# A change to a kernel

A Trainium2 kernel in Tile. Each change is traced through the code before it is run; then its result is given, and at the end why.

## The inputs

From the reference program:

~~~python
D_MODEL = 1024
BATCH = 1
SEQ = 512
DEPTH = 1
MEM_LEN = 256
MOBA_HEADS = 8
MOBA_HEAD_DIM = 64
MOBA_BLOCK = 256
MOBA_TOPK = 3
FOX_HEADS = 8
FOX_HEAD_DIM = 64
MEM_HEADS = 4
MEM_HEAD_DIM = 128
Q_BLOCK = 128
ROPE_THETA = 500000.0
ROPE_FRACTION_DIV = 4
N_BRANCHES = 3
D_FF = ((-((-8 * D_MODEL) // 3)) + 255) // 256 * 256
NORM_EPS = 1e-6
MOBA_WIDTH = MOBA_HEADS * MOBA_HEAD_DIM
FOX_WIDTH = FOX_HEADS * FOX_HEAD_DIM
MEM_WIDTH = MEM_HEADS * MEM_HEAD_DIM
IN_SIZES = (MOBA_WIDTH,) * 3 + (FOX_WIDTH,) * 3 + (FOX_HEADS, MEM_WIDTH) + (D_MODEL,) * N_BRANCHES
D_IN = sum(IN_SIZES)
kernel_name = "hybrid_moba_fox_memory_layer"
_drawn_inputs = setup_inputs
def setup_inputs(seed: int = 0) -> dict:
    key = jax.random.key(seed)
    ks = jax.random.split(key, 24)
    L = DEPTH
    def normal(k, shape, scale):
        return jax.random.normal(k, shape, jnp.float32) * scale
    def gain(k, shape):
        return 1.0 + 0.1 * jax.random.normal(k, shape, jnp.float32)
    return {
        "x": normal(ks[0], (BATCH, SEQ, D_MODEL), 1.0),
        "mem": normal(ks[1], (BATCH, MEM_LEN, D_MODEL), 1.0),
        "g_mix": gain(ks[2], (L, D_MODEL)),
        "w_in": normal(ks[3], (L, D_MODEL, D_IN), D_MODEL ** -0.5),
        "b_forget": 4.0 + 0.5 * jax.random.normal(ks[4], (L, FOX_HEADS), jnp.float32),
        "g_q_moba": gain(ks[5], (L, MOBA_HEAD_DIM)),
        "g_k_moba": gain(ks[6], (L, MOBA_HEAD_DIM)),
        "g_q_fox": gain(ks[7], (L, FOX_HEAD_DIM)),
        "g_k_fox": gain(ks[8], (L, FOX_HEAD_DIM)),
        "g_q_mem": gain(ks[9], (L, MEM_HEAD_DIM)),
        "g_k_mem": gain(ks[10], (L, MEM_HEAD_DIM)),
        "g_mem": gain(ks[11], (L, D_MODEL)),
        "w_mem_kv": normal(ks[12], (L, D_MODEL, 2 * MEM_WIDTH), D_MODEL ** -0.5),
        "w_br_moba": normal(ks[13], (L, MOBA_WIDTH, D_MODEL), MOBA_WIDTH ** -0.5),
        "w_br_fox": normal(ks[14], (L, FOX_WIDTH, D_MODEL), FOX_WIDTH ** -0.5),
        "w_br_mem": normal(ks[15], (L, MEM_WIDTH, D_MODEL), MEM_WIDTH ** -0.5),
        "w_out": normal(ks[16], (L, D_MODEL, D_MODEL), D_MODEL ** -0.5),
        "g_ffn": gain(ks[17], (L, D_MODEL)),
        "w_gate": normal(ks[18], (L, D_MODEL, D_FF), D_MODEL ** -0.5),
        "w_up": normal(ks[19], (L, D_MODEL, D_FF), D_MODEL ** -0.5),
        "w_down": normal(ks[20], (L, D_FF, D_MODEL), D_FF ** -0.5),
    }
def setup_inputs(seed=0):
    import zlib
    import numpy as np
    out = dict(_drawn_inputs(seed))
    spreads = {}
    factors = {'g_q_moba': 5.983,
     'g_k_moba': 5.891,
     'g_q_fox': 4.584,
     'g_k_fox': 4.977,
     'g_q_mem': 8.0,
     'g_k_mem': 8.0,
     'g_mem': 6.234}
    for name, (base, spread) in spreads.items():
        noise = np.random.default_rng([zlib.crc32(name.encode()), seed]).standard_normal(out[name].shape)
        drawn = base * np.exp(spread * noise) if base else spread * noise
        out[name] = jnp.asarray(drawn.astype(out[name].dtype))
    for name, factor in factors.items():
        out[name] = (out[name] * factor).astype(out[name].dtype)
    return out
~~~

## The kernel

This version passes the check below.

~~~python
from collections import deque
from contextlib import ExitStack
import numpy as np
import concourse.bass as bass
import concourse.tile as tile
from concourse import mybir
from concourse._compat import with_exitstack
from concourse.masks import make_identity
F32 = mybir.dt.float32
F32R = mybir.dt.float32r
AF = mybir.ActivationFunctionType
OP = mybir.AluOpType
AX = mybir.AxisListType
P = 128
S = 512
NT = S // P
M = 256
MT = M // P
D = 1024
KD = D // P
DFF = 2816
KF = DFF // P
EPS = 1e-6
BIG = 1e30
SLOT = 1056
NSLOT = 47
Q_M, K_M, V_M, Q_F, K_F, V_F, Q_C, A_M, A_F, A_C = (
    0, 512, 1024, 1536, 2048, 2560, 3080, 3592, 4616, 5640)
PASSES = ((0, 0), (0, 1), (1, 0))
def f32(ap):
    return ap.bitcast(F32)
@with_exitstack
def hybrid_layer(ctx, tc, rope, x, mem, g_mix, w_in, b_forget, g_q_moba, g_k_moba, g_q_fox,
                 g_k_fox, g_q_mem, g_k_mem, g_mem, w_mem_kv, w_br_moba, w_br_fox, w_br_mem,
                 w_out, g_ffn, w_gate, w_up, w_down, out):
    nc = tc.nc
    act, dve, pool, pe = nc.scalar, nc.vector, nc.gpsimd, nc.tensor
    consts = ctx.enter_context(tc.tile_pool(name="consts", bufs=1))
    U = ctx.enter_context(tc.tile_pool(name="u", bufs=1))
    small = ctx.enter_context(tc.tile_pool(name="small", bufs=6))
    psum = ctx.enter_context(tc.tile_pool(name="psum", bufs=1, space=bass.MemoryType.PSUM))
    dram = ctx.enter_context(tc.tile_pool(name="dram", bufs=1, space=bass.MemoryType.DRAM))
    ctx.enter_context(tc.manual_schedule())
    def slot(name, dt=F32):
        return U.tile([P, SLOT], dt, name=name, tag="u", bufs=NSLOT)
    table = [None]
    def use_table(name):
        if table[0] != name:
            act.preload_act_table_set(name)
            table[0] = name
    halves = {}
    def half_slot(name):
        t = halves.pop(name, None)
        if t is not None:
            return t[:, 512:1024]
        halves[name] = t = slot(name)
        return t[:, :512]
    BANKS = {"m": 3, "a": 5}
    def bank(tag):
        return psum.tile([P, 512], F32, name="ps_" + tag, tag=tag, bufs=BANKS[tag])
    def sm(name, w, bufs=6):
        return small.tile([P, w], F32, name=name, tag=name, bufs=bufs)
    def dsrc(t, offset, pattern):
        return bass.AP(tensor=t.tensor, offset=t.offset + offset, ap=pattern)
    pieces = []
    def plan_cols(w, rows, ncols, col, width):
        for k in range(0, rows // P, 4):
            pieces.append((dsrc(w, k * P * ncols + col, [[ncols, P], [P * ncols, 4], [1, width]]),
                           4, width))
    DIN = w_in.shape[2]
    for c in (0, 256):
        plan_cols(w_mem_kv, D, 1024, c, 256)
    for c in (512, 768):
        plan_cols(w_mem_kv, D, 1024, c, 256)
    for c in (0, 256):
        plan_cols(w_in, D, DIN, Q_C + c, 256)
    def plan_gates(a, wb, chunks):
        for c in chunks:
            plan_cols(w_in, D, DIN, a + 256 * c, 256)
            plan_cols(wb, 512, D, 256 * c, 256)
    for b in (K_M, Q_M, V_M):
        plan_cols(w_in, D, DIN, b, 256)
    plan_gates(A_C, w_br_mem, (0, 1))
    for b in (K_M, Q_M, V_M):
        plan_cols(w_in, D, DIN, b + 256, 256)
    plan_gates(A_C, w_br_mem, (2, 3))
    plan_cols(w_in, D, DIN, V_F + 256, 264)
    plan_cols(w_in, D, DIN, K_F + 256, 256)
    plan_cols(w_in, D, DIN, Q_F + 256, 256)
    plan_gates(A_M, w_br_moba, (0, 1))
    for b in (K_F, Q_F, V_F):
        plan_cols(w_in, D, DIN, b, 256)
    plan_gates(A_M, w_br_moba, (2, 3))
    plan_gates(A_F, w_br_fox, (0, 1, 2, 3))
    for c in range(0, D, 256):
        plan_cols(w_out, D, D, c, 256)
    for c in range(0, DFF, 256):
        plan_cols(w_gate, D, DFF, c, 256)
        plan_cols(w_up, D, DFF, c, 256)
    for k in range(KF):
        pieces.append((dsrc(w_down, k * P * D, [[D, P], [1, D]]), 1, D))
    raws, split = {}, {}
    st = {"load": 0, "split": 0, "take": 0}
    RAW_AHEAD = 3
    def load_next():
        i = st["load"]
        if i >= len(pieces):
            return
        src, nk, w = pieces[i]
        r = slot("w_raw")
        dst = r[:, :nk * w] if nk == 1 else r[:, :nk * w].rearrange("p (k c) -> p k c", k=nk)
        nc.sync.dma_start(dst, src)
        raws[i] = r
        st["load"] += 1
    def split_next():
        i = st["split"]
        if i >= len(pieces):
            return
        _, nk, w = pieces[i]
        n = nk * w
        if i not in split:
            split[i] = slot("w_hi", F32R), slot("w_lo", F32R)
            c = slice(0, n // 2)
        else:
            c = slice(n // 2, n)
        r, (hi, lo) = raws[i], split[i]
        act.activation(hi[:, c], r[:, c], AF.Copy)
        pend.append(lambda: dve.tensor_tensor(lo[:, c], r[:, c], f32(hi[:, c]), op=OP.subtract))
        if c.start:
            run_pend()
            raws.pop(i)
            split[i] = tuple(t[:, :n].rearrange("p (k c) -> p k c", k=nk) for t in (hi, lo))
            st["split"] += 1
            load_next()
    def take(n):
        while st["split"] < st["take"] + n:
            split_next()
        run_pend()
        got = [split.pop(st["take"] + j) for j in range(n)]
        st["take"] += n
        return got
    side = deque()
    deferred = []
    pace = {"credit": 0.0, "ns": 0, "n": 0}
    QUANTUM = 1300
    AHEAD = 2
    pend = []
    def run_pend():
        for fn in pend:
            fn()
        pend.clear()
    def run_due():
        due = [d for d in deferred if d[0] <= 1]
        deferred[:] = [[d[0] - 1, d[1]] for d in deferred if d[0] > 1]
        for d in due:
            d[1]()
    def tick():
        if st["split"] < st["take"] + AHEAD:
            split_next()
        run_due()
        if side:
            pace["credit"] += side[0][0]
            while pace["credit"] >= 1 and side:
                pace["credit"] -= 1
                side.popleft()[1]()
        if not side:
            pace["credit"] = 0.0
        run_pend()
    def mm(ps, lhsT, rhs, n, start, stop):
        if pace["ns"] >= QUANTUM:
            pace["ns"] = 0
            tick()
        pe.matmul(ps, lhsT, rhs, start=start, stop=stop)
        pace["ns"] += n * 0.42
    def flush_side():
        while side:
            side.popleft()[1]()
            run_pend()
            run_due()
            run_pend()
        for _ in range(2):
            run_due()
            run_pend()
    def beside(steps, rate):
        side.extend((rate, fn) for fn in steps)
    def later(n, fn):
        deferred.append([n, fn])
    def evac_split(hi, lo, src, scale=None, late=False):
        if scale is None:
            act.activation(hi, src, AF.Copy)
            def low():
                dve.tensor_tensor(lo, src, f32(hi), op=OP.subtract)
        else:
            act.activation(hi, src, AF.Copy, scale=scale)
            def low():
                dve.scalar_tensor_tensor(lo, src, scale, f32(hi), op0=OP.mult, op1=OP.subtract)
        if late:
            pend.append(low)
        else:
            low()
    def rsqrt(ss, inv_n, w, delay=None, rows=None, nh=1, out=None):
        v, y0, a, r = sm("rv", 16), sm("ry", 16), sm("ra", 16), sm("rr", 16)
        v, y0, a = v[:, :w], y0[:, :w], a[:, :w]
        r = r[:, :w] if out is None else out
        def by_rows(o, i):
            o3, i3 = (q.rearrange("p (t h) -> p t h", h=nh) for q in (o, i))
            dve.tensor_tensor(o3, i3, rows[:, :, None].to_broadcast([P, w // nh, nh]), op=OP.mult)
        def variance():
            if rows is not None:
                by_rows(ss, ss)
                by_rows(ss, ss)
            dve.tensor_scalar(v, ss, inv_n, EPS, op0=OP.mult, op1=OP.add)
        def estimate():
            use_table("natural_log_exp_and_others")
            act.activation(a, v, AF.Ln)
            act.activation(y0, a, AF.Exp, scale=-0.5)
        def newton():
            dve.tensor_tensor(a, y0, y0, op=OP.mult)
            dve.scalar_tensor_tensor(a, a, -0.5, v, op0=OP.mult, op1=OP.mult)
            dve.scalar_tensor_tensor(r, a, 1.5, y0, op0=OP.add, op1=OP.mult)
            if rows is not None:
                by_rows(r, r)
        for n, stage in enumerate((variance, estimate, newton)):
            if delay is None:
                stage()
            else:
                later(delay + n, stage)
        return r
    use_table("natural_log_exp_and_others")
    grow_mem = consts.tile([8, P], F32, name="grow_mem")
    nc.scalar.dma_start(grow_mem, g_mem.rearrange("o (k p) -> (o k) p", p=P))
    mem_h, x_t = [], []
    def load_mem(half):
        r = slot("mem_h")
        v = r[:, :1024].rearrange("p (t d) -> p t d", t=MT)
        nc.sync.dma_start(v, mem[0, :, half * 512:(half + 1) * 512].rearrange("(t p) d -> p t d", p=P))
        mem_h.append(v)
    def load_x():
        r = slot("x_t")
        t = len(x_t)
        nc.sync.dma_start(r[:, :D], x[0, t * P:(t + 1) * P, :])
        x_t.append(r)
    load_mem(0)
    load_next()
    load_mem(1)
    for _ in range(3):
        load_next()
    load_x()
    ident = consts.tile([P, P], F32, name="ident")
    make_identity(nc, ident)
    NG = 22
    GMIX, GFFN, GQF, GQM, GQC, GKF, GKM, GKC = 0, 8, 16, 17, 18, 19, 20, 21
    grow = consts.tile([NG, P], F32, name="grow")
    for _ in range(3):
        load_x()
    nc.gpsimd.dma_start(grow[0:8], g_mix.rearrange("o (k p) -> (o k) p", p=P))
    nc.gpsimd.dma_start(grow[8:16], g_ffn.rearrange("o (k p) -> (o k) p", p=P))
    for r, g in ((GQF, g_q_fox), (GQM, g_q_moba), (GKF, g_k_fox), (GKM, g_k_moba)):
        nc.gpsimd.dma_start(grow[r:r + 1].rearrange("o (a d) -> o a d", a=2),
                            dsrc(g, 0, [[64, 1], [0, 2], [1, 64]]))
    nc.gpsimd.dma_start(grow[GQC:GQC + 1], g_q_mem)
    nc.gpsimd.dma_start(grow[GKC:GKC + 1], g_k_mem)
    rope_t = consts.tile([P, NT, 32], F32, name="rope_t")
    nc.gpsimd.dma_start(rope_t, rope)
    grot = consts.tile([P, 2, 16], F32, name="grot")
    nc.gpsimd.dma_start(grot[:, 0], dsrc(g_q_moba, 0, [[0, P], [1, 16]]))
    nc.gpsimd.dma_start(grot[:, 1], dsrc(g_k_moba, 0, [[0, P], [1, 16]]))
    bfor = consts.tile([P, 8], F32, name="bfor")
    nc.gpsimd.dma_start(bfor, dsrc(b_forget, 0, [[0, P], [1, 8]]))
    mz = consts.tile([P, 512], F32, name="mz")
    pool.memset(mz, 0.0)
    pool.affine_select(mz[:, 384:512], mz[:, 384:512], pattern=[[-1, P]], compare_op=OP.is_ge,
                       fill=BIG, base=0, channel_multiplier=1)
    gcol_mem = consts.tile([P, 8], F32, name="gcol_mem")
    gcol = consts.tile([P, NG], F32, name="gcol")
    cg = consts.tile([P, 2, NT, 16], F32, name="cg")
    sg = consts.tile([P, 2, NT, 16], F32, name="sg")
    tp = bank("a")
    pe.transpose(tp[:, :8], grow_mem, ident[:8, :8])
    dve.tensor_copy(gcol_mem, tp[:, :8])
    mhT = []
    def turn_mem(half):
        banks = [bank("a"), bank("a")]
        mslots = [slot("mhT", F32R) for _ in range(2)]
        for b in range(2):
            for kk in range(2):
                for t in range(MT):
                    k = 2 * b + kk
                    pe.transpose(banks[b][:, kk * 256 + t * P:kk * 256 + (t + 1) * P],
                                 mem_h[half][:, t, k * P:(k + 1) * P], ident)
        for kk in range(2):
            for b in range(2):
                k = 4 * half + 2 * b + kk
                hi, lo = (mslots[b][:, kk * 512 + o:kk * 512 + o + 256] for o in (0, 256))
                evac_split(hi, lo, banks[b][:, kk * 256:(kk + 1) * 256], gcol_mem[:, k:k + 1])
        for b in range(2):
            for kk in range(2):
                mhT.append(tuple(mslots[b][:, kk * 512 + o:kk * 512 + o + 256] for o in (0, 256)))
    ssp, ssm = sm("ssp", 4, 1), sm("ssm", 2, 1)
    def mem_square(t, half):
        act.activation(half_slot("sqm"), mem_h[half][:, t, :], AF.Square,
                       accum_out=ssp[:, 2 * t + half:2 * t + half + 1])
    def small_gains():
        tg = bank("a")
        pe.transpose(tg[:, :NG], grow, ident[:NG, :NG])
        dve.tensor_copy(gcol, tg[:, :NG])
        for a in (0, 64):
            dve.memset(gcol[a:a + 16, GQM:GQM + 1], 1.0)
            dve.memset(gcol[a:a + 16, GKM:GKM + 1], 1.0)
        dve.tensor_scalar(gcol[:, GQF:GQM + 1], gcol[:, GQF:GQM + 1], -(64.0 ** -0.5), None, op0=OP.mult)
        dve.tensor_scalar(gcol[:, GQC:GQC + 1], gcol[:, GQC:GQC + 1], -(128.0 ** -0.5), None, op0=OP.mult)
        for j in range(2):
            g = grot[:, j:j + 1, :].to_broadcast([P, NT, 16])
            pool.tensor_tensor(cg[:, j], rope_t[:, :, 0:16], g, op=OP.mult)
            for a in (0, 8):
                g8 = grot[:, j:j + 1, 8 - a:16 - a].to_broadcast([P, NT, 8])
                pool.tensor_tensor(sg[:, j, :, a:a + 8], rope_t[:, :, 16 + a:24 + a], g8, op=OP.mult)
    def tok_group(lhs, t, W, n, tag="m"):
        ps = bank(tag)
        nk = len(lhs)
        for k in range(nk):
            for a, b in PASSES:
                mm(ps[:, :n], lhs[k][a][:, t * P:(t + 1) * P], W[k // 4][b][:, k % 4, :n], n,
                   (k == 0 and (a, b) == PASSES[0]), (k == nk - 1 and (a, b) == PASSES[-1]))
        return ps
    def mem_groups():
        ps = [bank("m"), bank("m")]
        for half in range(2):
            W = take(1)[0]
            for t in range(MT):
                for k in range(4 * half, 4 * half + 4):
                    for a, b in PASSES:
                        mm(ps[t][:, :256], mhT[k][a][:, t * P:(t + 1) * P], W[b][:, k % 4, :], 256,
                           (k == 0 and (a, b) == PASSES[0]), (k == KD - 1 and (a, b) == PASSES[-1]))
        return ps
    def head_chunk(lhs, ntok, d, kind, gc, dst, blk0, lag=9, pre=None, rows=None):
        if lhs is not None:
            W = take(2)
        nh = 256 // d
        raw = slot("raw")
        ss = sm("ss", 16, 4)
        for t in range(ntok):
            ps = tok_group(lhs, t, W, 256) if lhs is not None else pre[t]
            r = raw[:, t * 256:(t + 1) * 256]
            act.activation(r, ps[:, :256], AF.Copy)
            sq = small.tile([P, 256], F32, name="sq", tag="sq", bufs=2)
            act.activation(sq, r, AF.Square)
            pend.append(lambda t=t, sq=sq: dve.tensor_reduce(
                ss[:, t * nh:(t + 1) * nh], sq.rearrange("p (h d) -> p h d", h=nh),
                axis=AX.X, op=OP.add))
            if t == ntok - 1:
                w = ntok * nh
                e = 2 if rows is None else lag - 5
                rs = rsqrt(ss[:, :w], 1.0 / d, w, e, rows=rows, nh=nh)
                def norm(t0, t1):
                    n = (t1 - t0) * nh
                    r3 = raw[:, t0 * 256:t1 * 256].rearrange("p (g d) -> p g d", d=d)
                    pool.tensor_tensor(r3, r3, rs[:, t0 * nh:t1 * nh, None].to_broadcast([P, n, d]),
                                       op=OP.mult)
                def rotate():
                    j = 0 if gc == GQM else 1
                    r4 = raw[:, :ntok * 256].rearrange("p (t h d) -> p t h d", t=ntok, h=nh)
                    tmp = small.tile([P, ntok, nh, 16], F32, name="rtmp", tag="rtmp", bufs=2)
                    for a in (0, 8):
                        pool.tensor_tensor(
                            tmp[:, :, :, a:a + 8], r4[:, :, :, 8 - a:16 - a],
                            sg[:, j, :, None, a:a + 8].to_broadcast([P, ntok, nh, 8]), op=OP.mult)
                    pool.tensor_tensor(r4[:, :, :, :16], r4[:, :, :, :16],
                                       cg[:, j, :, None, :].to_broadcast([P, ntok, nh, 16]), op=OP.mult)
                    pool.tensor_tensor(r4[:, :, :, :16], r4[:, :, :, :16], tmp, op=OP.add)
                later(e + 3, lambda: norm(0, 2))
                if ntok == NT:
                    later(e + 4, lambda: norm(2, 4))
                if kind == "rope":
                    later(e + 5, rotate)
                def turn_pair(blk):
                    tb = bank("a")
                    for tt in range(ntok):
                        pe.transpose(tb[:, tt * P:(tt + 1) * P],
                                     raw[:, tt * 256 + blk * P:tt * 256 + (blk + 1) * P], ident)
                    g = gcol[:, gc:gc + 1]
                    if gc in (GQM, GQF):
                        o = slot("qT", F32R)
                        dst[blk0 + blk] = o
                        o2 = [(o[:, 0:512], o[:, 0:512]), (o[:, 512:1024], o[:, 512:1024])]
                    else:
                        ks = [slot("kT", F32R), slot("kT", F32R)]
                        dst[blk0 + blk] = ks
                        o2 = [(k[:, 0:512], k[:, 512:1024]) for k in ks]
                    for h, (hi, lo) in enumerate(o2):
                        r = slice(64 * h, 64 * h + 64)
                        act.activation(hi[r], tb[r], AF.Copy, scale=g[r])
                    for h, (hi, lo) in enumerate(o2):
                        r = slice(64 * h, 64 * h + 64)
                        q = slice(64 - 64 * h, 128 - 64 * h)
                        dve.scalar_tensor_tensor(lo[q if gc in (GQM, GQF) else r], tb[r], g[r],
                                                 f32(hi[r]), op0=OP.mult, op1=OP.subtract)
                    if gc not in (GQM, GQF):
                        def double():
                            nc.gpsimd.dma_start(ks[0][64:128, :1024], ks[0][0:64, :1024])
                            nc.gpsimd.dma_start(ks[1][0:64, :1024], ks[1][64:128, :1024])
                        later(1, double)
                def turn(blk):
                    if d == 64:
                        return turn_pair(blk)
                    tb = bank("a")
                    w = ntok * P
                    for tt in range(ntok):
                        pe.transpose(tb[:, tt * P:(tt + 1) * P],
                                     raw[:, tt * 256 + blk * P:tt * 256 + (blk + 1) * P], ident)
                    o = slot("qkT", F32R)
                    evac_split(o[:, :w], o[:, w:2 * w], tb[:, :w], gcol[:, gc:gc + 1])
                    dst[blk0 + blk] = (o[:, :w], o[:, w:2 * w])
                later(lag, lambda: turn(0))
                later(lag + 1, lambda: turn(1))
    QC, KC, VC = {}, {}, {}
    QM, KM, VM = {}, {}, {}
    QF, KF_, VF = {}, {}, {}
    hT = []
    ssx = sm("ssx", NT, 1)
    def square_x(t):
        act.activation(slot("junk")[:, :D], x_t[t][:, :D], AF.Square, accum_out=ssx[:, t:t + 1])
    def scale_x(t):
        r = rsx[t // 2][:, t % 2:t % 2 + 1]
        e = pool if t < 2 else dve
        e.tensor_scalar(x_t[t][:, :D], x_t[t][:, :D], r, 1.0, op0=OP.mult, op1=OP.mult)
    rsx = {}
    def rms_x(half):
        rsx[half] = rsqrt(ssx[:, 2 * half:2 * half + 2], 1.0 / D, 2, 1)
        later(4, lambda: scale_x(2 * half))
        later(4, lambda: scale_x(2 * half + 1))
    def turn_x(k):
        tb = bank("a")
        for t in range(NT):
            pe.transpose(tb[:, t * P:(t + 1) * P], x_t[t][:, k * P:(k + 1) * P], ident)
        o = slot("hT", F32R)
        evac_split(o[:, :512], o[:, 512:1024], tb, gcol[:, GMIX + k:GMIX + k + 1])
        hT.append((o[:, :512], o[:, 512:1024]))
    def idle():
        pass
    rs_mem = sm("rsm", MT, 1)
    def rms_mem():
        dve.tensor_reduce(ssm, ssp.rearrange("p (t a) -> p t a", a=2), axis=AX.X, op=OP.add)
        rsqrt(ssm, 1.0 / D, 2, 1, out=rs_mem)
    def both(f, *args):
        return lambda: [f(*a) for a in args]
    def last_square(t):
        square_x(t)
        rms_x(t // 2)
    beside([both(mem_square, (0, 0), (1, 0)), both(mem_square, (0, 1), (1, 1)), rms_mem, lambda: square_x(0), lambda: last_square(1), small_gains, lambda: square_x(2), lambda: last_square(3), idle, idle, idle, idle] + [both(turn_x, (k,), (k + 1,)) for k in range(0, KD, 2)], 1.0)
    split_next()
    split_next()
    turn_mem(0)
    turn_mem(1)
    for c in range(2):
        pre = mem_groups()
        head_chunk(None, MT, 128, "plain", GKC, KC, 2 * c, lag=10, pre=pre, rows=rs_mem)
    vslots = [slot("memv", F32R) for _ in range(MT)]
    for c in range(2):
        pre = mem_groups()
        for t in range(MT):
            ps = pre[t]
            hi, lo = (vslots[t][:, o + c * 256:o + (c + 1) * 256] for o in (0, 512))
            evac_split(hi, lo, ps[:, :256], rs_mem[:, t:t + 1])
    flush_side()
    for c in range(2):
        head_chunk(hT, NT, 128, "plain", GQC, QC, 2 * c)
    YC, YM, YF = {}, {}, {}
    def mem_attention():
        state = {}
        def scores(h, u):
            ps = bank("a")
            for i2 in range(2):
                i = 2 * u + i2
                for a, b in PASSES:
                    pe.matmul(ps[:, i2 * 256:(i2 + 1) * 256], QC[h][a][:, i * P:(i + 1) * P],
                              KC[h][b], start=(a, b) == PASSES[0], stop=(a, b) == PASSES[-1])
            state["s", h, u] = ps
        def softmax(h, u):
            ps = state.pop(("s", h, u))
            pt = half_slot("p_t")
            mn, sume, rc = sm("mn", 2), sm("se", 2), sm("rc", 2)
            dve.tensor_reduce(mn, ps.rearrange("p (a b) -> p a b", a=2), axis=AX.X, op=OP.min)
            state["p", h, u] = pt, ps, mn, sume, rc
        def exps(h, u):
            pt, ps, mn, sume, rc = state["p", h, u]
            for i2 in range(2):
                act.activation(pt[:, i2 * 256:(i2 + 1) * 256], ps[:, i2 * 256:(i2 + 1) * 256], AF.Exp,
                               scale=-1.0, bias=mn[:, i2:i2 + 1], accum_out=sume[:, i2:i2 + 1])
            def scale():
                dve.reciprocal(rc, sume)
                for i2 in range(2):
                    c = slice(i2 * 256, (i2 + 1) * 256)
                    pool.tensor_scalar(pt[:, c], pt[:, c], rc[:, i2:i2 + 1], 1.0, op0=OP.mult,
                                       op1=OP.mult)
            later(1, scale)
        def turn(h, u):
            if u == 0:
                state["t", h] = slot("memph", F32R), slot("mempl", F32R)
            pt = state.pop(("p", h, u))[0]
            tb = bank("a")
            for j in range(2):
                for i2 in range(2):
                    pe.transpose(tb[:, j * 256 + i2 * P:j * 256 + (i2 + 1) * P],
                                 pt[:, i2 * 256 + j * P:i2 * 256 + (j + 1) * P], ident)
            hi, lo = (t[:, :1024].rearrange("p (j q) -> p j q", j=2)[:, :, u * 256:(u + 1) * 256]
                      for t in state["t", h])
            evac_split(hi, lo, tb.rearrange("p (j q) -> p j q", j=2), late=True)
        def values(h):
            PT = state.pop(("t", h))
            yb = bank("a")
            for j in range(2):
                for a, b in PASSES:
                    pe.matmul(yb, vslots[j][:, a * 512 + h * P:a * 512 + (h + 1) * P],
                              PT[b][:, j * 512:(j + 1) * 512],
                              start=(j == 0 and (a, b) == PASSES[0]),
                              stop=(j == 1 and (a, b) == PASSES[-1]))
            o = slot("yT", F32R)
            evac_split(o[:, :512], o[:, 512:1024], yb, late=True)
            YC[h] = (o[:, :512], o[:, 512:1024])
        units = [(h, u) for h in range(4) for u in range(2)]
        steps = []
        for n in range(len(units) + 4):
            def step(n=n):
                if n < len(units):
                    scores(*units[n])
                    softmax(*units[n])
                if 0 <= n - 4 < len(units) and units[n - 4][1] == 1:
                    values(units[n - 4][0])
                if 0 <= n - 2 < len(units):
                    turn(*units[n - 2])
                if n < len(units):
                    exps(*units[n])
            steps.append(step)
        return steps
    def attention(pairs, Q, K, V, Y, bias):
        state = {}
        def scores(p, s, i):
            nk = (i + 1) * P
            n = max(256, nk)
            ps = bank("a")
            for b in range(2):
                pe.matmul(ps[:, :n], Q[p][:, s * 512 + i * P:s * 512 + (i + 1) * P],
                          K[p][s][:, b * 512:b * 512 + n], start=b == 0, stop=b == 1)
            state["s", p, s, i] = ps
        def softmax(p, s, i):
            nk = (i + 1) * P
            ps = state.pop(("s", p, s, i))
            pt = half_slot("p_t")
            mn, sume, rc = sm("mn", 2), sm("se", 2), sm("rc", 2)
            mn, sume, rc = mn[:, :1], sume[:, :1], rc[:, :1]
            if bias is None:
                dve.tensor_tensor_reduce(pt[:, :nk], ps[:, :nk], mz[:, 384 - i * P:512], op0=OP.add,
                                         op1=OP.min, scale=1.0, scalar=3e38, accum_out=mn)
            else:
                cb = bias[2 * p + s]
                first = 3e38
                if i:
                    m0 = sm("m0", 1)
                    dve.tensor_tensor_reduce(pt[:, :i * P], ps[:, :i * P], cb[:, :i * P], op0=OP.add,
                                             op1=OP.min, scale=1.0, scalar=3e38, accum_out=m0)
                    first = m0
                dve.tensor_tensor_reduce(pt[:, i * P:nk], ps[:, i * P:nk],
                                         cb[:, 512 + i * P:512 + nk], op0=OP.add, op1=OP.min,
                                         scale=1.0, scalar=first, accum_out=mn)
            state["p", p, s, i] = pt, mn, sume, rc
        def exps(p, s, i):
            nk = (i + 1) * P
            pt, mn, sume, rc = state["p", p, s, i]
            act.activation(pt[:, :nk], pt[:, :nk], AF.Exp, scale=-1.0, bias=mn, accum_out=sume)
            def scale():
                dve.reciprocal(rc, sume)
                pool.tensor_scalar(pt[:, :nk], pt[:, :nk], rc, 1.0, op0=OP.mult, op1=OP.mult)
            later(1, scale)
        def turn(p, s, i):
            half = i // 2
            if i % 2 == 0:
                if half == 0:
                    t = slot("pt0", F32R)[:, :1024].rearrange("p (a j q) -> p a j q", a=2, j=2)
                    state["t", p, s, half] = t[:, 0], t[:, 1]
                else:
                    state["t", p, s, half] = tuple(
                        slot("pt1", F32R)[:, :1024].rearrange("p (j q) -> p j q", j=4)
                        for _ in range(2))
                for t in state["t", p, s, half]:
                    pool.memset(f32(t[:, i + 1, 0:P]), 0.0)
            pt = state.pop(("p", p, s, i))[0]
            tb = bank("a")
            for j in range(i + 1):
                pe.transpose(tb[:, j * P:(j + 1) * P], pt[:, j * P:(j + 1) * P], ident)
            o = (i % 2) * P
            hi, lo = (t[:, :i + 1, o:o + P] for t in state["t", p, s, half])
            evac_split(hi, lo, tb[:, :(i + 1) * P].rearrange("p (j q) -> p j q", q=P), late=True)
        def values(p, s, half):
            PT = state.pop(("t", p, s, half))
            nj = 2 * half + 2
            yb = bank("a")
            for j in range(nj):
                for b in range(2):
                    pe.matmul(yb[:, :256], V[p][:, j, 2 * s:2 * s + 2, :], PT[b][:, j, :],
                              start=(j == 0 and b == 0), stop=(j == nj - 1 and b == 1))
            if (s, half) == (0, 0):
                state["y", p] = half_slot("y32")
            y32 = state["y", p]
            own, oth = slice(64 * s, 64 * s + 64), slice(64 - 64 * s, 128 - 64 * s)
            c = slice(half * 256, half * 256 + 256)
            act.activation(y32[own, c], yb[oth, :256], AF.Copy)
            pend.append(lambda: dve.tensor_tensor(y32[own, c], yb[own, :256], y32[own, c], op=OP.add))
            if (s, half) == (1, 1):
                def finish():
                    o = slot("yT", F32R)
                    evac_split(o[:, :512], o[:, 512:1024], y32, late=True)
                    Y[p] = (o[:, :512], o[:, 512:1024])
                later(1, finish)
                state.pop(("y", p))
        units = [(p, s, 2 * half + e) for p in pairs for half in range(2) for s in range(2)
                 for e in range(2)]
        LAG = 4
        steps = []
        for n in range(len(units) + LAG + 2):
            def step(n=n):
                if n < len(units):
                    scores(*units[n])
                    softmax(*units[n])
                m = n - LAG - 2
                if 0 <= m < len(units) and units[m][2] % 2 == 1:
                    p, s, i = units[m]
                    values(p, s, i // 2)
                m += 2
                if 0 <= m < len(units):
                    turn(*units[m])
                if n < len(units):
                    exps(*units[n])
            steps.append(step)
        return steps
    def v_chunk(V, pairs, n=256, extra=None):
        W = take(2)
        for p in pairs:
            V[p] = slot("v", F32R)[:, :1024].rearrange("p (j s d) -> p j s d", j=4, s=4)
        for t in range(NT):
            ps = tok_group(hT, t, W, n)
            for a, p in enumerate(pairs):
                src = ps[:, a * P:(a + 1) * P].rearrange("p (s d) -> p s d", s=2)
                evac_split(V[p][:, t, 0:4:3, :], V[p][:, t, 1:3, :], src, late=True)
            if extra is not None:
                extra(t, ps)
    acc, mg = {}, {}
    def feat_group(W, f, rhs, ps, c0=0, n=512):
        nk = len(rhs)
        for k in range(nk):
            for a, b in PASSES:
                mm(ps[:, c0:c0 + n], W[k // 4][a][:, k % 4, f * P:(f + 1) * P],
                   rhs[k][b][:, c0:c0 + n], n,
                   (k == 0 and (a, b) == PASSES[0]), (k == nk - 1 and (a, b) == PASSES[-1]))
    def gate_chunk(bi, Y, jc):
        if bi == 0:
            acc[jc] = slot("acc")
        W = take(2)
        th = slot("th")
        for f in range(2):
            ps = bank("m")
            feat_group(W, f, hT, ps)
            use_table("exp_and_others")
            act.activation(th[:, f * 512:(f + 1) * 512], ps, AF.Tanh, scale=0.5)
        W = take(1)
        if any(p not in Y for p in range(4)):
            flush_side()
        rhs = [Y[p] for p in range(4)]
        for f in range(2):
            ps = bank("m")
            feat_group(W, f, rhs, ps)
            t = th[:, f * 512:(f + 1) * 512]
            a = acc[jc][:, f * 512:(f + 1) * 512]
            if bi == 0:
                dve.scalar_tensor_tensor(a, t, 1.0, ps, op0=OP.add, op1=OP.mult)
                continue
            dve.scalar_tensor_tensor(t, t, 1.0, ps, op0=OP.add, op1=OP.mult)
            if bi == 1:
                pool.tensor_tensor(a, a, t, op=OP.add)
                continue
            dve.tensor_tensor(a, a, t, op=OP.add)
            o = slot("mg", F32R)
            hi, lo = o[:, :512], o[:, 512:1024]
            act.activation(hi, a, AF.Copy, scale=0.5)
            dve.scalar_tensor_tensor(lo, a, 0.5, f32(hi), op0=OP.mult, op1=OP.subtract)
            mg[2 * jc + f] = (hi, lo)
    head_chunk(hT, NT, 64, "rope", GKM, KM, 0)
    later(3, lambda: beside(mem_attention(), 0.75))
    head_chunk(hT, NT, 64, "rope", GQM, QM, 0)
    v_chunk(VM, (0, 1))
    later(4, lambda: beside(attention((0, 1), QM, KM, VM, YM, None), 0.5))
    for jc in (0, 1):
        gate_chunk(0, YC, jc)
    head_chunk(hT, NT, 64, "rope", GKM, KM, 2)
    head_chunk(hT, NT, 64, "rope", GQM, QM, 2)
    v_chunk(VM, (2, 3))
    later(4, lambda: beside(attention((2, 3), QM, KM, VM, YM, None), 0.5))
    for jc in (2, 3):
        gate_chunk(0, YC, jc)
    z = consts.tile([P, NT, 8], F32, name="z")
    bias = {}
    def forget(t, ps):
        dve.tensor_tensor(z[:, t, :], ps[:, 256:264], bfor, op=OP.add)
        if t == NT - 1:
            w = NT * 8
            zf = z.rearrange("p t h -> p (t h)")
            a, e, s, q, r = (small.tile([P, w], F32, name="lf" + str(j), tag="lf" + str(j), bufs=1)
                             for j in range(5))
            def f1():
                act.activation(a, zf, AF.Abs)
                act.activation(e, a, AF.Exp, scale=-1.0)
            def f2():
                dve.tensor_scalar(a, e, 2.0, None, op0=OP.add)
                dve.reciprocal(s, a)
                dve.tensor_tensor(s, s, e, op=OP.mult)
                dve.tensor_tensor(q, s, s, op=OP.mult)
                dve.tensor_scalar(r, q, 1.0 / 17, 1.0 / 15, op0=OP.mult, op1=OP.add)
            def f3(ns):
                for n in ns:
                    dve.tensor_tensor(r, r, q, op=OP.mult)
                    dve.tensor_scalar(r, r, 1.0 / n, None, op0=OP.add)
            def f4():
                dve.scalar_tensor_tensor(r, r, 2.0, s, op0=OP.mult, op1=OP.mult)
                dve.scalar_tensor_tensor(r, zf, 0.0, r, op0=OP.min, op1=OP.subtract)
            def cum():
                tb = bank("a")
                for tt in range(NT):
                    pe.transpose(tb[:8, tt * P:(tt + 1) * P], r[:, tt * 8:(tt + 1) * 8], ident)
                c = slot("cum")
                dve.memset(c[:8, 512:1024], 0.0)
                dve.tensor_tensor_scan(c[:8, 0:512], tb[:8, :], c[:8, 512:1024], initial=0.0,
                                       op0=OP.add, op1=OP.add)
                cd = dram.tile([8, 512], F32, name="cum_d")
                nc.scalar.dma_start(cd, c[:8, 0:512])
                state_c.append(cd)
            later(1, f1)
            later(2, f2)
            for j, n in enumerate((13, 11, 9, 7, 5, 3, 1)):
                later(3 + j, lambda n=n: f3((n,)))
            later(10, f4)
            later(12, cum)
    state_c = []
    def load_bias(h):
        b = bias[h] = slot("ckb")
        nc.scalar.dma_start(b[:, :512], state_c[0][h:h + 1, :].to_broadcast([P, 512]))
    def mask_bias(h):
        b = bias[h]
        pool.tensor_tensor(b[:, 512:1024].rearrange("p (a k) -> p a k", a=4),
                           b[:, :512].rearrange("p (a k) -> p a k", a=4),
                           mz[:, None, 384:512].to_broadcast([P, 4, P]), op=OP.add)
    v_chunk(VF, (2, 3), 264, forget)
    head_chunk(hT, NT, 64, "plain", GKF, KF_, 2)
    head_chunk(hT, NT, 64, "plain", GQF, QF, 2)
    for h in (4, 5, 6, 7):
        load_bias(h)
    for h in (4, 5, 6, 7):
        later(h, lambda h=h: mask_bias(h))
    later(12, lambda: beside(attention((2, 3), QF, KF_, VF, YF, bias), 0.65))
    for jc in (0, 1):
        gate_chunk(1, YM, jc)
    head_chunk(hT, NT, 64, "plain", GKF, KF_, 0)
    head_chunk(hT, NT, 64, "plain", GQF, QF, 0)
    for h in (0, 1, 2, 3):
        load_bias(h)
    v_chunk(VF, (0, 1))
    for h in (0, 1, 2, 3):
        later(h + 1, lambda h=h: mask_bias(h))
    later(4, lambda: beside(attention((0, 1), QF, KF_, VF, YF, bias), 0.85))
    for jc in (2, 3):
        gate_chunk(1, YM, jc)
    for jc in range(4):
        gate_chunk(2, YF, jc)
    use_table("natural_log_exp_and_others")
    mgl = [mg[j] for j in range(KD)]
    x1 = []
    for t in range(NT):
        r = slot("x1")
        nc.sync.dma_start(r[:, :D], x[0, t * P:(t + 1) * P, :])
        x1.append(r)
    ss2 = consts.tile([P, NT, 4], F32, name="ss2")
    def out_group(t, c, W):
        ps = tok_group(mgl, t, W, 256)
        xs = x1[t][:, c * 256:(c + 1) * 256]
        dve.tensor_tensor(xs, ps[:, :256], xs, op=OP.add)
        sq = small.tile([P, 256], F32, name="sq", tag="sq", bufs=2)
        act.activation(sq, xs, AF.Square, accum_out=ss2[:, t, c:c + 1])
    for c in range(2):
        W = take(2)
        for t in range(NT):
            out_group(t, c, W)
    W2, W3 = take(2), take(2)
    h2 = {}
    h2T = []
    def norm2(t):
        s1 = sm("s1", 1, 4)
        dve.tensor_reduce(s1, ss2[:, t, :], axis=AX.X, op=OP.add)
        r = rsqrt(s1, 1.0 / D, 1)
        h2[t] = slot("h2")
        dve.tensor_scalar(h2[t][:, :D], x1[t][:, :D], r, None, op0=OP.mult)
    def turn2(u):
        for b4, tag in enumerate("aaaa"):
            tb = bank(tag)
            for k2 in range(2):
                k = 2 * b4 + k2
                for t2 in range(2):
                    o = k2 * 256 + t2 * P
                    pe.transpose(tb[:, o:o + P], h2[2 * u + t2][:, k * P:(k + 1) * P], ident)
            for k2 in range(2):
                k = 2 * b4 + k2
                if u == 0:
                    o = slot("h2T", F32R)
                    h2T.append((o[:, :512], o[:, 512:1024]))
                hi, lo = (a[:, u * 256:(u + 1) * 256] for a in h2T[k])
                evac_split(hi, lo, tb[:, k2 * 256:(k2 + 1) * 256], gcol[:, GFFN + k:GFFN + k + 1])
    for t in range(NT):
        out_group(t, 2, W2)
        out_group(t, 3, W3)
        norm2(t)
        if t == 2:
            turn2(0)
    use_table("silu_and_others")
    gT = []
    def glu(sl, ps_g):
        act.activation(sl, ps_g, AF.Silu)
    def glu_end(sl, ps_u):
        dve.tensor_tensor(sl, sl, ps_u, op=OP.mult)
        o = slot("gT", F32R)
        evac_split(o[:, :512], o[:, 512:1024], sl)
        gT.append((o[:, :512], o[:, 512:1024]))
    Wg, Wu = take(2), take(2)
    ps4 = [bank("m"), bank("m"), bank("m"), bank("a")]
    for half in range(2):
        for n, (W, f) in enumerate(((Wg, 0), (Wg, 1), (Wu, 0), (Wu, 1))):
            feat_group(W, f, h2T, ps4[n], half * 256, 256)
            if half == 0 and n == 1:
                turn2(1)
    sl = slot("silu")
    for f in range(2):
        glu(sl[:, f * 512:(f + 1) * 512], ps4[f])
    for f in range(2):
        glu_end(sl[:, f * 512:(f + 1) * 512], ps4[2 + f])
    for c in range(1, DFF // 256):
        Wg = take(2)
        sl = slot("silu")
        for f in range(2):
            ps = bank("m")
            feat_group(Wg, f, h2T, ps)
            glu(sl[:, f * 512:(f + 1) * 512], ps)
        Wu = take(2)
        for f in range(2):
            ps = bank("m")
            feat_group(Wu, f, h2T, ps)
            glu_end(sl[:, f * 512:(f + 1) * 512], ps)
    accs = [bank(tag) for tag in "aaaaammm"]
    TAIL = 6
    def down(t, n, k, W):
        ps = accs[2 * t + n]
        for a, b in PASSES:
            mm(ps, gT[k][a][:, t * P:(t + 1) * P], W[b][:, 0, n * 512:(n + 1) * 512], 512,
               (k == 0 and (a, b) == PASSES[0]), (k == KF - 1 and (a, b) == PASSES[-1]))
    for k in range(KF - TAIL):
        W = take(1)[0]
        for t in range(NT):
            for n in range(2):
                down(t, n, k, W)
    Ws = take(TAIL)
    for t in range(NT):
        for n in range(2):
            for j in range(TAIL):
                down(t, n, KF - TAIL + j, Ws[j])
            o = slot("o")
            dve.tensor_tensor(o[:, :512], accs[2 * t + n], x1[t][:, n * 512:(n + 1) * 512], op=OP.add)
            nc.sync.dma_start(out[0, t * P:(t + 1) * P, n * 512:(n + 1) * 512], o[:, :512])
def rope_table():
    half, rot = 8, 16
    inv = (np.float32(1.0) / (np.float32(500000.0) ** (
        np.arange(half, dtype=np.float32) * np.float32(2.0) / np.float32(rot)))).astype(np.float32)
    ang = np.arange(S, dtype=np.float32)[:, None] * inv[None, :]
    cos, sin = np.cos(ang), np.sin(ang)
    t = np.concatenate([cos, cos, -sin, sin], axis=1).astype(np.float32)
    return np.ascontiguousarray(t.reshape(NT, P, 32).transpose(1, 0, 2))
_INS = ['x', 'mem', 'g_mix', 'w_in', 'b_forget', 'g_q_moba', 'g_k_moba', 'g_q_fox', 'g_k_fox',
        'g_q_mem', 'g_k_mem', 'g_mem', 'w_mem_kv', 'w_br_moba', 'w_br_fox', 'w_br_mem', 'w_out',
        'g_ffn', 'w_gate', 'w_up', 'w_down']
_OUTS = [((1, 512, 1024), 'float32')]
def kernel(**inputs):
    import concourse.bacc as _bacc
    from concourse.bass_utils import run_bass_kernel_spmd as _run
    nc = _bacc.Bacc("TRN2", target_bir_lowering=False, num_devices=1)
    arrays, args = {}, []
    rope = rope_table()
    arrays["const_rope"] = rope
    args.append(nc.dram_tensor("const_rope", rope.shape, F32, kind="ExternalInput").ap())
    for name in _INS:
        a = np.ascontiguousarray(inputs[name])
        arrays[f"in_{name}_dram"] = a
        args.append(nc.dram_tensor(f"in_{name}_dram", a.shape, mybir.dt.from_np(a.dtype),
                                   kind="ExternalInput").ap())
    for i, (shape, dtype) in enumerate(_OUTS):
        dt = mybir.dt.from_np(np.dtype(dtype))
        args.append(nc.dram_tensor(f"out_{i}_dram", shape, dt, kind="ExternalOutput").ap())
    with tile.TileContext(nc) as tc:
        hybrid_layer(tc, *args)
    r = _run(nc, [arrays], core_ids=[0])
    return r.results[0]["out_0_dram"]
~~~

## The check

Each version is built for the chip and then run in the instruction-level simulator with its race detector on. The run must end, and the outputs must be finite and agree with the reference within bounds. A version can fail by a data race, a semaphore race, a deadlock, NaN or inf, wrong values, a read of memory that it has not written, or a refusal by the build. The simulator fills memory that was never written with NaN and refuses most reads of bytes that still belong to an earlier tile. Tile gives a tile its slot at its first write; tiles of one tag take their slots in the order in which the code first writes them, while other ready work may be reordered; a deadlock over slots is found when the kernel is built.

## Change 1, to the kernel above

~~~diff
--- before.py
+++ after.py
@@ -447,7 +447,7 @@
     def last_square(t):
         square_x(t)
         rms_x(t // 2)
-    beside([both(mem_square, (0, 0), (1, 0)), both(mem_square, (0, 1), (1, 1)), rms_mem, lambda: square_x(0), lambda: last_square(1), small_gains, lambda: square_x(2), lambda: last_square(3), idle, idle, idle, idle] + [both(turn_x, (k,), (k + 1,)) for k in range(0, KD, 2)], 1.0)
+    beside([both(mem_square, (0, 0), (1, 0)), lambda: square_x(0), lambda: last_square(1), lambda: square_x(2), lambda: last_square(3), both(mem_square, (0, 1), (1, 1)), rms_mem,  small_gains] + [both(turn_x, (k,)) for k in range(0, KD)], 1.0)
     split_next()
     split_next()
     turn_mem(0)
~~~

### Trace

**Step 1, the diff.** There is one hunk, the `beside([...], 1.0)` list.
- `mem_square` for half 1 moves from step 1 to step 5. It touches `ssp` and a "sqm" slot of tag "u".
- `rms_mem` moves from step 2 to step 6. It touches `ssm` and `rs_mem`.
- The x squares move from steps 3, 4, 6, 7 to steps 1, 2, 3, 4. They touch `ssx`, `rsx` and `x_t`.
- `small_gains` moves from step 5 to step 7. It touches `gcol`, `cg` and `sg`.
- The four `idle` steps go. `turn_x` becomes eight single steps, 8 to 15, with one bank of tag "a" and one `hT` slot each.
- The list still has 16 steps.

**Step 2, tick clock.** Ticks come only from `mm`, when `pace["ns"] >= QUANTUM` (1300). A `mem_groups` matmul adds 256 * 0.42 = 107.52; twelve give 1290.24 and thirteen give 1397.76, so a tick runs before matmuls 13, 26, 39, 52 and so on, counting from 0. One `mem_groups()` has 2 halves * 2 t * 4 k * 3 passes = 48 matmuls. Ticks 0, 1, 2 fall in the first group, 3 to 6 in the second (52, 65, 78, 91), 7 to 10 in the third (104 to 143) and 11 to 13 in the fourth (156, 169, 182). At rate 1.0 each tick runs `run_due()` and then one side step, so step n runs at tick n. Steps 14 and 15 are left for `flush_side()`.

**Step 3, x scaling against `turn_x`.** Can `turn_x(0)` transpose unscaled rows? `last_square(3)` at tick 4 registers `later(4, ...)` for `scale_x(2)` and `scale_x(3)`. The counter goes 4 to 3 at tick 5, 2 at tick 6, 1 at tick 7, and is due at tick 8. Within tick 8 `run_due()` precedes `side.popleft()[1]()`, so the scaling is issued ahead of `turn_x(0)`. The flush begins after tick 13, so its different order (step first, then due) does not reach this pair. For half 0, registered at tick 2, the scaling is due at tick 6. The removed `idle` steps therefore leave exactly enough delay.

**Step 4, gains.** `turn_x` reads `gcol[:, GMIX + k:...]`. `small_gains` writes `gcol` at step 7, before step 8. `turn(0)` of the first key chunk is registered after tick 2 with lag 10, so it runs at tick 12, after that write too.

**Step 5, `ssp` and `ssm`.** `rms_mem` reduces all four columns of `ssp`: half 0 is written at step 0 and half 1 at step 5, both before step 6. No column is left unwritten.

**Step 6, who writes `rs_mem`, and when?** `rms_mem` calls `rsqrt(ssm, 1.0 / D, 2, 1, out=rs_mem)`. Only `newton` writes `r`, which is `rs_mem` here, and it is registered by `later(delay + n, stage)` with 1 + 2 = 3. From tick 6 that makes `variance` due at tick 7, `estimate` at tick 8 and `newton` at tick 9. Under the old list `rms_mem` ran at tick 2 and the write came at tick 5.

**Step 7, who reads `rs_mem` first?** `head_chunk(None, MT, 128, "plain", GKC, KC, 2 * c, lag=10, pre=pre, rows=rs_mem)` for c = 0 is called after group one, that is after tick 2. Inside it `e = 2 if rows is None else lag - 5` gives 5, so its `variance` is registered with 5: 4 at tick 3, 3 at tick 4, 2 at tick 5, 1 at tick 6, due at tick 7. That stage starts with `by_rows(ss, ss)` twice, whose second operand is `rows[:, :, None].to_broadcast(...)`, which is `rs_mem`. The read comes at tick 7 and the only write at tick 9. `rs_mem = sm("rsm", MT, 1)` has no earlier write, neither memset nor DMA. Dependencies follow the order in which the code issues accesses, so no edge can make the tick 7 read wait for the later write; it reads bytes that nothing has written.

**Step 8, later users.** For c = 1 the call comes after tick 6, so its `variance` is due at tick 11, after the write. The value `evac_split(..., rs_mem[:, t:t + 1])` of group three comes after tick 10, also in order. The c = 0 `newton` is due at tick 9. It was registered ahead of the memory `newton`, and `due` keeps list order, so its `by_rows(r, r)` also reads `rs_mem` before the write in that tick.

**Step 9, forecast.** The x and gain reorderings close. The first key chunk reads `rs_mem` two ticks before its sole producer, fixed by the matmul count and certain on every schedule. Expected is a refused read of unwritten memory; NaN reaching the keys, or a builder refusal of a tile read before any write, is less likely as the first report.

Verdict before the run: it reads memory that it has not written, or goes out of bounds (chance of passing: 3 in 100).

### Result

The version read memory that it had not written, or went out of bounds.

~~~text
RuntimeError: Attempt to read data for sbuf tensor rsm_130 (id: 30) accessed memory that's uninitialized
~~~

## Trying a fix

Steps 6 and 7 found this: the message's `rsm_130` is `rs_mem`, allocated by `sm("rsm", MT, 1)` and read at tick 7 before `newton` writes it at tick 9. The chunk must start at tick 10; `lag=13` gives `e` = 8 and keeps the new list.

~~~diff
--- before.py
+++ after.py
@@ -455,5 +455,5 @@
     for c in range(2):
         pre = mem_groups()
-        head_chunk(None, MT, 128, "plain", GKC, KC, 2 * c, lag=10, pre=pre, rows=rs_mem)
+        head_chunk(None, MT, 128, "plain", GKC, KC, 2 * c, lag=13, pre=pre, rows=rs_mem)
     vslots = [slot("memv", F32R) for _ in range(MT)]
     for c in range(2):
~~~

The c = 0 stages move to ticks 10, 11 and 12, `norm` to 13, the turns to 15 and 16, all after the write. For c = 1 the turns fall at 19 and 20, inside the query chunks and before `mem_attention` reads `KC`. Raw slots live longer, but a rough count stays near 40 of 47. The remaining risk is a slot or bank order fault, judged small. Chance of passing: 88 in 100.

The patched version passed the check.

The run confirms that the build and the simulator accept the reordered list with `lag=13`; the patched version was not run on a chip. The patch cures the fault. It gives up promptness: both key chunks finish three ticks later, though c = 1 already read after the write. Moving the half 1 squares and `rms_mem` so that `rms_mem` runs at step 3 or earlier would also end this read. As single steps, however, they push `last_square(3)` from step 4 to step 6 and its scaling to tick 10, so `turn_x(0)` at step 8 would transpose unscaled rows unless the turns wait until step 10 or steps are merged (not run).

## Why change 1 failed

Tile orders accesses as the code issues them, so a write issued later cannot feed an earlier read. Before the change the list itself protected these lines: `rms_mem` at step 2 put the write two ticks ahead of the first key chunk's `variance`, and nothing else tied the two.

By the code a chip could be harmed too: `ss` and then `rs` would be scaled by whatever bytes the slot held, which can give wrong memory keys, as with zero or NaN bytes (not run).

The trace in hindsight. Step 7 decided it, with step 6; both hold. The result settles the doubt in step 9 between a refused read, NaN and a builder refusal: the program was built and the simulator refused the read. The failing run stopped there and did not test steps 3 and 4 on `scale_x` and `gcol`. The patched version keeps the new list and passes, which agrees with them. No step rested on left-out lines.

To carry over. When steps in a paced queue are reordered, recount for each moved producer the tick of its final delayed write, not of its call, and compare it with the tick of every reader elsewhere, delayed or direct; where both fall in one tick, compare the order in which they are issued.
